# A change to a kernel

A Trainium2 kernel in raw Bass. Each change is traced through the code before it is run; then its result is given, and at the end why.

## The inputs

From the reference program:

~~~python
D_MODEL = 1024
BATCH = 1
SEQ = 512
DEPTH = 1
MEM_LEN = 256
CONV_CH = D_MODEL
CONV_K = 31
DIFF_HEADS = D_MODEL // 128
DIFF_HEAD_DIM = 64
DIFF_V_DIM = 2 * DIFF_HEAD_DIM
DIFF_WIDTH = DIFF_HEADS * DIFF_V_DIM
X_HEADS = 4
X_HEAD_DIM = D_MODEL // X_HEADS
X_WIDTH = X_HEADS * X_HEAD_DIM
N_BRANCH = 3
Q_BLOCK = 128
IN_SIZES = (
    2 * CONV_CH,
    CONV_CH,
    DIFF_WIDTH,
    DIFF_WIDTH,
    DIFF_WIDTH,
    DIFF_WIDTH,
    X_WIDTH,
    X_WIDTH,
    N_BRANCH * D_MODEL,
)
IN_COLS = sum(IN_SIZES)
IN_SPLITS = tuple(int(c) for c in np.cumsum(IN_SIZES)[:-1])
MIX_A = D_MODEL // 2
MIX_B = D_MODEL - MIX_A
CHUNK = 128
A_GROUPS = 4
A_GROUP_DIM = MIX_A // A_GROUPS
B_HEAD_DIM = 64
B_HEADS = MIX_B // B_HEAD_DIM
LORA_W = 64
LORA_A = 64
LORA_G = 160
RWKV_COLS = 3 * MIX_B + LORA_W + LORA_A + LORA_G
IN_COLS_2 = 2 * MIX_A + RWKV_COLS
FFN_HIDDEN = ((8 * D_MODEL + 3 * 256 - 1) // (3 * 256)) * 256
ALPHA = (2 * DEPTH) ** 0.25
LN_EPS = 1e-5
def setup_inputs(seed=0):
    out = dict(first_inputs(seed))
    for name, value in second_inputs(seed + 1).items():
        if name != "x":
            out[name + "_2"] = value
    return out
def setup_inputs(seed=0):
    import zlib
    import numpy as np
    out = dict(_drawn_inputs(seed))
    spreads = {}
    factors = {'mem_norm_g': 8.0,
     'conv_dw_b': 7.106,
     'conv_ln_g': 5.176,
     'conv_ln_b': 31.511,
     'diff_qn_g': 4.538,
     'diff_kn_g': 4.833,
     'lambda_q1': 3.237,
     'lambda_q2': 200.0,
     'diff_subln_g': 4.407,
     'x_qn_g': 8.0,
     'x_kn_g': 8.0,
     'emb_ln_b_2': 2.793,
     'b_ada_2': 4.839,
     'sg_ln_g_2': 29.589,
     'sg_ln_b_2': 64.0,
     'b_s_2': 7.138,
     'w_up_2': 8.0,
     'a0_2': 8.0,
     'a_up_2': 3.065,
     'k_k_2': 182.474,
     'k_a_2': 8.0,
     'r_k_2': 3.428,
     'lnx_g_2': 28.423,
     'lnx_b_2': 64.0,
     'ln1_b_2': 2.82,
     'ln2_b_2': 2.905}
    for name, (base, spread) in spreads.items():
        noise = np.random.default_rng([zlib.crc32(name.encode()), seed]).standard_normal(out[name].shape)
        drawn = base * np.exp(spread * noise) if base else spread * noise
        out[name] = __import__('jax').numpy.asarray(drawn.astype(out[name].dtype))
    for name, factor in factors.items():
        out[name] = (out[name] * factor).astype(out[name].dtype)
    return out
~~~

## The kernel

This version passes the check below. Parts that the changes do not touch are left out, as marked.

~~~python
import math
import numpy as np
import concourse.bass as bass
from concourse import mybir
FP32 = mybir.dt.float32
FP32R = mybir.dt.float32r
ACT = mybir.ActivationFunctionType
ALU = mybir.AluOpType
AX = mybir.AxisListType.X
P = 128
D = 1024
S = 512
M = 256
KT = D // P
TT = S // P
MT = M // P
# ... lines 17 to 25 left out
FFN = ((8 * D + 3 * 256 - 1) // (3 * 256)) * 256
FT = FFN // P
# ... lines 28 to 30 left out
UNIT = 1024
# ... lines 32 to 34 left out
RAW, SPLIT = 4, 3
LEAD = {1: 5, 2: 6}
# ... lines 37 to 61 left out
        for pair in range(KT // 2):
# ... lines 63 to 81 left out
    for half in range(2):
# ... lines 83 to 102 left out
    for half in range(2):
# ... lines 104 to 109 left out
    for half in range(2):
# ... lines 111 to 121 left out
TILES = {"xv": MT, "dv": TT, "w_out": TT, "pv": TT, "w_out_2": TT, "ffn_out": TT}
class Signal:
    def __init__(self, sem, step=1):
        self.sem, self.step, self.count, self.value, self.counting = sem, step, 0, {}, True
    def up(self, *key):
        self.count += self.step
        if self.counting:
            assert key not in self.value, key
            self.value[key] = self.count
        assert self.value[key] == self.count, key
        return self.sem, self.step
    def at(self, *key):
        return self.sem, self.value.get(key, 1) if self.counting else self.value[key]
    def again(self):
        self.count, self.counting = 0, False
class Chain:
    def __init__(self, sem):
        self.sem, self.count = sem, 0
    def up(self):
        self.count += 1
        return self.sem, 1
    def last(self):
        return self.sem, self.count
    def again(self):
        self.count = 0
# ... lines 147 to 149 left out
    def take(self, engine, signal, *key):
        if self.free is not None:
            engine.wait_ge(*self.free[0].at(*self.free[1]))
        self.free = (signal, key)
        return self.ap
# ... lines 155 to 157 left out
    def take(self, engine, use, signal, *key):
        place = self.places[self.uses % len(self.places)]
        self.uses += 1
        assert self.of.get(use, place.ap) is place.ap, use
        self.of[use] = place.ap
        return place.take(engine, signal, *key)
# ... lines 164 to 174 left out
        self.nc, self.at, self.end = nc, at, end
# ... lines 176 to 184 left out
def view(t):
    return t.bitcast(FP32)
# ... lines 187 to 192 left out
def build(nc, dram, out):
    plan = unit_plan()
    index = {entry[0]: n for n, entry in enumerate(plan)}
    weights_of = [n for n, entry in enumerate(plan) if entry[2] != "A"]
    turn_of = {u: n for n, u in enumerate(weights_of)}
# ... lines 198 to 210 left out
    parts = [usable.pair(f"weight{n}", [P, UNIT]) for n in range(SPLIT)]
    scratch = [usable(f"scratch{n}", [P, S]) for n in range(8)]
    ident = usable("ident", [P, P])
# ... lines 214 to 219 left out
    fold = usable("fold", [P, 4, KT])
# ... lines 221 to 231 left out
    h_T = here.pair("h_T", [P, KT, S])
# ... lines 233 to 246 left out
    mem_T = here.pair("mem_T", [P, KT, M])
# ... lines 248 to 256 left out
    x_in = [here(f"x_in{t}", [P, D]) for t in range(TT)]
    here = Map(nc, vx_at, END)
    mem_in = [here(f"mem_in{t}", [P, D]) for t in range(MT)]
    here = Map(nc, cross_at, END)
    distance = here("distance", [P, S])
    bias = [here(f"bias{n}", [P, S]) for n in range(2)]
# ... lines 263 to 272 left out
    x_rows = [second(f"x_rows{t}", [P, D]) for t in range(TT)]
# ... lines 274 to 290 left out
    h2_T = here.pair("h2_T", [P, KT, S])
# ... lines 292 to 306 left out
    h3_T = here.pair("h3_T", [P, KT, S])
    here = Map(nc, const_at, END)
    hidden = [here.pair(f"hidden{n}", [P, S]) for n in range(11)]
# ... lines 310 to 320 left out
    units, stats, side = bank_ring((0, 1, 2)), bank_ring((3,)), bank_ring((4, 5, 6, 7))
# ... lines 322 to 325 left out
    half_places, last_places = bank_ring((0, 1, 2, 3)), bank_ring(range(8))
    places = [Place(t[:, :]) for t in (*scratch, *more)]
    def place_ring(numbers, extra=()):
        rings.append(Ring([places[n] for n in numbers] + [Place(t[:, :]) for t in extra]))
        return rings[-1]
    conv_gate_ring, sq_ring, conv_r_ring = place_ring((0, 1)), place_ring((2, 3, 4)), place_ring((5,))
    silu_ring, norm_ring, norm_ring_q = place_ring((6, 7, 10)), place_ring((8, 9, 0, 1)), place_ring((8, 9))
    x_gate_ring, p_ring, merge_ring = place_ring((0, 1, 2, 3)), place_ring((4, 5, 6, 7)), place_ring((8, 9, 10, 0, 1))
    norm_ring_d, d_gate_ring, o_ring = place_ring((0, 1)), place_ring((2, 3)), place_ring((4,))
    last_merge_ring = place_ring((0, 1), late_gates)
    act_ring = place_ring((0, 1, 2, 3))
    sg_ring, shifted_ring = place_ring((0, 1, 2, 3)), place_ring((), shifted)
    s_ring = place_ring((), (*scratch[5:8], *more))
    s_out_ring, product_ring = place_ring((), scratch[5:7]), place_ring((), scratch[5:8])
    change_ring = place_ring((), scratch[7:8])
    final_ring = place_ring((), (scratch[7], *scratch[0:4]))
    f_logw, f_a, f_sq, f_wall, s_sq, f_total, f_kk = scratch[0:7]
    gate_tiles = {2: scratch[0:2], 5: scratch[5:7]}
    def column(name, n=0):
        at = COLUMN_AT[name] + n
        return columns[:, at:at + 1]
# ... lines 347 to 355 left out
    EPS6, EPS5, EPSG, SHIFT = eps[:, 0:1], eps[:, 1:2], eps[:, 2:3], eps[:, 3:4]
    class Mix:
        def __init__(self, part):
            self.part = part
        def __getitem__(self, key):
            lanes, k, tokens = key
            return y_a[self.part][lanes, k, tokens] if k < FW else y_b[lanes, k - FW, self.part, tokens]
    def head_rows(m):
        return slice((m % 2) * HALF, (m % 2 + 1) * HALF)
    def cut(n, size=P):
        return slice(n * size, (n + 1) * size)
# ... lines 367 to 372 left out
    act_own = chain("act_own")
# ... lines 374 to 378 left out
    product = signal("product")
# ... lines 380 to 389 left out
    turned, turned_hi, turned_lo = signal("turned"), signal("turned_hi"), signal("turned_lo")
# ... lines 391 to 405 left out
    row_ready, row_stat, row_root = signal("row_ready"), signal("row_stat"), signal("row_root")
# ... lines 407 to 416 left out
    hidden_hi, hidden_lo = signal("ffn_hi"), signal("ffn_lo")
    moved = signal("residual_moved")
# ... lines 419 to 421 left out
        progress.update(hi=0, lo=0)
        table[0] = None
    def mm3(pe, o, lhs, rhs, start, stop):
        pe.matmul(o, lhs[0], rhs[0], start=start, stop=False)
        pe.matmul(o, lhs[0], rhs[1], start=False, stop=False)
        return pe.matmul(o, lhs[1], rhs[0], start=False, stop=stop)
    def activate(act, o, i, func, bias=0.0, scale=1.0, accum=None):
        if func in (ACT.Exp, ACT.Ln) and table[0] != LN_EXP:
            act.preload_act_table_set(LN_EXP)
            table[0] = LN_EXP
        elif func not in (ACT.Exp, ACT.Ln, ACT.Copy, ACT.Square, ACT.Identity):
            table[0] = func
        if accum is None:
            return act.activation(o, i, func, bias=bias, scale=scale)
        return act.activation(o, i, func, bias=bias, scale=scale, accum_out=accum)
# ... lines 437 to 439 left out
    def given_back(u):
        label = plan[u][0]
        if label[0] in TILES and label[0] != "ffn_out" and label[-1] == KT // 2 - 1:
            return product.at(*label[:-1], "tile", TILES[label[0]] - 1)
        return product.at(*label)
    def feed_hi(act, count=1):
        for _ in range(count):
            n = progress["hi"]
            if n == len(weights_of):
                return
            progress["hi"] += 1
            u = weights_of[n]
            act.wait_ge(*raw_loaded[u % RAW].at(u))
            if n >= SPLIT:
                act.wait_ge(*given_back(weights_of[n - SPLIT]))
            act.activation(parts[n % SPLIT][0][:, :], raw[u % RAW][:, :], ACT.Copy).then_inc(*weight_hi.up(u))
    def lo_ready(u):
        return weight_lo_pool.at(u) if u in by_pool else weight_lo.at(u)
    def split_lo(engine, u, ready):
        hi, lo = parts[turn_of[u] % SPLIT]
        engine.wait_ge(*weight_hi.at(u))
        engine.tensor_tensor(lo[:, :], raw[u % RAW][:, :], view(hi[:, :]), ALU.subtract).then_inc(*ready.up(u))
    def feed_lo(dve, count=1):
        for _ in range(count):
            while progress["lo"] < len(plan):
                u = progress["lo"]
                progress["lo"] += 1
                slot = raw[u % RAW][:, :]
                if plan[u][2] == "A":
                    _, v, k = plan[u][0]
                    dve.wait_ge(*raw_loaded[u % RAW].at(u))
                    if v == 0 and k == 0:
                        dve.wait_ge(*silu_row_ready.at())
                    dve.scalar_tensor_tensor(out=slot, in0=slot, scalar=1.0, in1=silu_row[:, :], op0=ALU.mult, op1=ALU.mult,
                                             accum_out=mod[:, v, k:k + 1]).then_inc(*ada_done.up(u))
                    continue
                if u not in by_pool:
                    split_lo(dve, u, weight_lo)
                break
# ... lines 479 to 540 left out
        for half in range(2):
# ... lines 542 to 590 left out
    def feature_unit(pe, label, bank, rhs, width=S, mid=None, ready=None):
        u = index[label]
        hi, lo = parts[turn_of[u] % SPLIT]
        pe.wait_ge(*lo_ready(u))
        for k in range(KT):
            if ready:
                pe.wait_ge(*ready(k))
            done = mm3(pe, bank[:, 0:width], (hi[:, cut(k)], lo[:, cut(k)]), (rhs[0][:, k, 0:width], rhs[1][:, k, 0:width]),
                       k == 0, k == KT - 1)
            if k == KT // 2 - 1 and mid:
                mid()
        done.then_inc(*product.up(*label))
    def token_unit(pe, label, pair, out_banks, lhs, bank_of):
        u = index[(*label, pair)]
        hi, lo = parts[turn_of[u] % SPLIT]
        tiles, last = TILES[label[0]], pair == KT // 2 - 1
        pe.wait_ge(*lo_ready(u))
        for t in range(tiles):
            if pair == 0:
                out_banks.append(bank_of(t))
            for j in range(2):
                k = 2 * pair + j
                done = mm3(pe, out_banks[t], (lhs[0][:, k, cut(t)], lhs[1][:, k, cut(t)]),
                           (hi[:, cut(j, 512)], lo[:, cut(j, 512)]), k == 0, k == KT - 1)
            if last:
# ... lines 616 to 646 stand in the diff
        pe_keys(pe)
        for d in range(KT):
            feature_unit(pe, ("proj", 0, d), unit_bank(pe, ("proj", 0, d)), branch,
                         ready=(lambda k: branch_lo.at("conv", k)) if d == 0 else None)
# ... lines 651 to 658 left out
        bank = stats.take(pe, "mean", conv_centred, KT - 1) if n == 0 else stats["mean"]
        pe.wait_ge(*conv_done.at(n))
        done = pe.matmul(bank, ones_all[:, :], conv[:, n, :], start=n == 0, stop=n == KT - 1)
# ... lines 662 to 664 left out
        bank = stats.take(pe, "conv_sq", conv_r) if n == 0 else stats["conv_sq"]
        pe.wait_ge(*conv_sq.at(n))
        pe.matmul(bank, ones_all[:, :], sq_ring["conv", n], start=n == 0, stop=n == KT - 1).then_inc(*conv_summed.up(n))
    def pe_keys(pe):
        def key_sum(h):
            bank = (key_sums if h < 2 else stats).take(pe, ("k_sum", h), norm_r, "xk", h)
            for c in range(2):
# ... lines 672 to 678 stand in the diff
            if i == 2:
                key_sum(0)
                pe_conv_mean(pe, KT - 1)
# ... lines 682 to 686 left out
        for half in range(2):
            out_banks = []
# ... lines 689 to 693 left out
        bank = side.take(pe, ("xs", h, t), expd, "x", h, t)
# ... lines 695 to 701 left out
        bank = side.take(pe, ("xt", h, t), p_lo, "x", h, t)
# ... lines 703 to 707 left out
        bank = side.take(pe, ("xo", h, c), o_gated, "x", h, c)
# ... lines 709 to 715 left out
    def pe_cross(pe):
# ... lines 717 to 749 left out
        for step in range(KT + LEAD[1]):
            if step >= LEAD[1]:
                label = ("proj", 1, step - LEAD[1])
                feature_unit(pe, label, unit_bank(pe, label), branch,
                             ready=(lambda k: branch_lo.at("cross", k)) if step == LEAD[1] else None)
            if step < KT:
                label = ("merge", 1, step)
# ... lines 757 to 775 left out
        bank = side.take(pe, ("dt", h, t), p_lo, "d", h, t)
# ... lines 777 to 781 left out
        bank = side.take(pe, ("do", h), o_normed, h)
# ... lines 783 to 790 left out
        bank = stats.take(pe, ("do", h), o_r, h)
# ... lines 792 to 794 left out
        bank = stats.take(pe, (what, h), norm_r, what, h)
        pe.wait_ge(*norm_sq.at(what, h))
        pe.matmul(bank, ones_head[:, :], norm_ring_d[what, h], start=True, stop=True).then_inc(*norm_sum.up(what, h))
    def pe_differential(pe):
# ... lines 799 to 821 left out
        for h in range(HEADS):
# ... lines 823 to 826 left out
            if h in DV_AT:
                half = DV_AT[h]
                out_banks = []
# ... lines 830 to 843 left out
        for step in range(KT + LEAD[2]):
            if step >= LEAD[2]:
                label = ("proj", 2, step - LEAD[2])
                feature_unit(pe, label, unit_bank(pe, label), branch,
                             ready=(lambda k: branch_lo.at("diff", k)) if step == LEAD[2] else None)
            if step < KT:
                label = ("merge", 2, step)
                feature_unit(pe, label, unit_bank(pe, label), h_T, mid=middle.get(step))
# ... lines 852 to 858 left out
                pe_diff_turn(pe, h - 1, 3)
    def pe_first_out(pe):
# ... lines 861 to 875 stand in the diff
        for n in range(15):
            feature_unit(pe, ("rwkv", n), unit_bank(pe, ("rwkv", n)), h2_T)
            if n in (2, 4, 6, 8):
                t = n // 2 - 1
                bank = side.take(pe, ("sg", t), sg_out, t)
# ... lines 881 to 883 left out
                for g in range(4):
                    done = mm3(pe, bank[:, cut(g)], (v_sg[0][:, cut(g)], v_sg[1][:, cut(g)]),
# ... lines 886 to 889 left out
        bank = wide.take(pe, ("w", f), act_f, f, "log_w")
        pe.matmul(bank, lora_w[0:HALF, cols], lora_in[0:HALF, :], start=True, stop=True).then_inc(*pe_f.up(f, "w"))
        bank = wide.take(pe, ("a", f), act_f, f, "a")
        pe.matmul(bank, lora_w[HALF:P, cols], lora_in[HALF:P, :], start=True, stop=True).then_inc(*pe_f.up(f, "a"))
        yield
        bank = stats.take(pe, ("kk", f), dve_f, f, "clamped")
# ... lines 896 to 900 left out
        bank = stats.take(pe, ("bonus", f), dve_f, f, "bonus")
# ... lines 902 to 915 left out
    def pe_half(pe, f, half):
# ... lines 917 to 920 left out
        tiles = [2 * half, 2 * half + 1]
# ... lines 922 to 931 left out
        bank = wide.take(pe, ("NT", f, half), dve_c, f, half, "N")
# ... lines 933 to 958 left out
        bank = wide.take(pe, ("LkV", f, half), act_c, f, half, "LkV")
# ... lines 960 to 964 left out
        bank = wide.take(pe, ("GH", f, half), act_c, f, half, "GH")
# ... lines 966 to 1002 left out
        bank = wide.take(pe, ("later", f), dve_s, f, "later")
# ... lines 1004 to 1008 left out
        bank = wide.take(pe, ("mean", f), dve_s, f, "centred")
# ... lines 1010 to 1012 left out
        bank = wide.take(pe, ("var", f), act_s, f, "r")
# ... lines 1014 to 1016 left out
        bank = wide.take(pe, ("gate", f), dve_s, f, "y")
# ... lines 1018 to 1037 left out
    def pe_gate_rows(pe, v):
        for half in range(2):
            bank = units.take(pe, ("gate", v, half), gate_row, v, half)
            pe.wait_ge(*diagonal.at(v, half))
            pe.matmul(bank, ones_all[:, :], gate_tiles[v][half][:, :], start=True, stop=True).then_inc(*gate_sum.up(v, half))
    def pe_second_out(pe):
        pe_gate_rows(pe, 2)
        pe.wait_ge(*ya_lo.at(TT - 1))
        pe.wait_ge(*yb_lo.at(FW - 1))
# ... lines 1047 to 1076 stand in the diff
        activate(act, o, log, ACT.Exp, scale=-0.5).then_inc(*got)
    def act_square_rows(act, what, t, source, loaded):
        act.wait_ge(*loaded.at())
# ... lines 1080 to 1089 stand in the diff
    def act_norm_root(act, what, h, bank, o, size, width=S):
        act.wait_ge(*norm_sum.at(what, h))
        act_root(act, o[:, 0:width], bank[:, 0:width], o[:, 0:width], 1.0 / size, EPS6, norm_r.up(what, h))
    def act_branch_hi(act, name, n, source, step):
        act.wait_ge(*step)
        act.activation(branch[0][:, n, :], source, ACT.Copy).then_inc(*branch_hi.up(name, n))
    def act_program(act):
# ... lines 1097 to 1106 stand in the diff
            feed_hi(act)
            act_take(act, ("conv_gate", n), conv_gates[:, n, :], ACT.Silu)
            feed_hi(act)
# ... lines 1110 to 1112 left out
            feed_hi(act)
            if n == 0:
                for t in range(MT):
                    act_square_rows(act, "mem", t, mem_in[t], mem_loaded[t])
                act.wait_ge(*c_loaded.at())
# ... lines 1118 to 1124 stand in the diff
        act_cross(act)
        act_differential(act)
        act_first_out(act)
# ... lines 1128 to 1131 left out
    def act_conv_out(act, n):
        act.wait_ge(*conv_tapped.at(n))
        act.activation(conv[:, n, :], conv_places["conv", n], ACT.Copy).then_inc(*conv_done.up(n))
    def act_keys(act):
        def squares(h):
            for c in range(2):
                o = norm_ring.take(act, ("xk", h, c), norm_lo, "xk", h, c)
                act.wait_ge(*product.at("xk", 2 * h + c))
                act.activation(o[:, 0:M], key_places["xk", 2 * h + c][:, 0:M], ACT.Square).then_inc(*norm_sq.up("xk", h, c))
# ... lines 1141 to 1189 left out
        for half in range(2):
# ... lines 1191 to 1194 left out
    def act_cross(act):
# ... lines 1196 to 1251 left out
        for step in range(KT + LEAD[1]):
# ... lines 1253 to 1257 left out
            if step < KT:
                feed_hi(act)
                label = ("merge", 1, step)
# ... lines 1261 to 1270 left out
    def act_differential(act):
# ... lines 1272 to 1349 left out
        for step in range(KT + LEAD[2]):
# ... lines 1351 to 1366 left out
            if step < KT:
                feed_hi(act)
                label = ("merge", 2, step)
# ... lines 1370 to 1382 left out
            if step == KT:
                act.wait_ge(*product.at("merge", 2, KT - 1))
            for d in Y_AT_STEP.get(step, ()):
                act_y_hi(act, d)
    def act_y_hi(act, d):
        act.wait_ge(*y_added.at(2, d))
# ... lines 1389 to 1412 stand in the diff
            feed_hi(act)
            act_take(act, ("pu", n), u_T[:, n, :], ACT.Gelu_apprx_tanh)
        feed_hi(act, KT // 2)
        for t in range(TT):
            v = sg_ring.take(act, t, sg_lo, t)
            act.wait_ge(*product.at("pv", 0, "tile", t))
            activate(act, v, side["pv", t], ACT.Gelu_apprx_tanh).then_inc(*sg_gelu.up(t))
        for n in range(15):
            feed_hi(act)
            o = shifted_ring.take(act, n, shift_done, n)
            act.wait_ge(*product.at("rwkv", n))
            act.activation(o[:, 1:1 + S], units["rwkv", n], ACT.Copy).then_inc(*taken["act"].up("rwkv", n))
            if n in (0, 2, 4, 6):
# ... lines 1426 to 1430 left out
                act.activation(v_sg[0][:, :], sg_ring[t], ACT.Copy).then_inc(*sg_hi.up(t))
# ... lines 1432 to 1498 left out
    def act_states(act, f):
# ... lines 1500 to 1511 left out
        act.activation(y_b[:, f, 0, :], k_T[:, f, :], ACT.Copy).then_inc(*yb_hi.up(f))
# ... lines 1513 to 1519 left out
    def act_gate_rows(act, v):
        for half in range(2):
            act.wait_ge(*gate_sum.at(v, half))
# ... lines 1523 to 1534 stand in the diff
            act_take(act, ("ffn_g", n), gate, ACT.Silu)
# ... lines 1536 to 1542 stand in the diff
    def mult(dve, o, a, b):
        return dve.tensor_tensor(o, a, b, ALU.mult)
    def fused(dve, o, a, scalar, b, op0, op1):
        return dve.scalar_tensor_tensor(out=o, in0=a, scalar=scalar, in1=b, op0=op0, op1=op1)
# ... lines 1547 to 1556 stand in the diff
    def dve_branch_lo(dve, name, n, source):
        dve_rest(dve, branch[1][:, n, :], source, branch[0][:, n, :], branch_hi.at(name, n)).then_inc(*branch_lo.up(name, n))
    def dve_row_stat(dve, what, t, source, pieces):
        found = spot(ROW_SPOT[what], t, "stats", n=6 * pieces)
        for n in range(pieces):
            dve.bn_stats(found[:, 6 * n:6 * n + 6], source[:, cut(n, 512)]).then_inc(*dve_own.up())
        dve.wait_ge(*dve_own.last())
        dve.bn_aggr(spot(ROW_SPOT[what], t, "mv", n=2), found).then_inc(*row_stat.up(what, t))
    def dve_row_norm(dve, what, t, source, got):
        dve.wait_ge(*row_root.at(what, t))
        dve.tensor_scalar(source, source, spot(ROW_SPOT[what], t, "mv", n=2)[:, 0:1], spot(ROW_SPOT[what], t, "r"), ALU.subtract,
                          ALU.mult).then_inc(*got)
    def dve_program(dve):
# ... lines 1570 to 1578 stand in the diff
            dve.wait_ge(*product.at("conv_a", n))
            mult(dve, u_pad[n % 2][:, PAD:PAD + S], units["conv_a", n], conv_gate_ring[n]).then_inc(*taken["dve"].up("conv_a", n))
            if n == 1:
                for t in range(MT):
                    dve_root_rows(dve, "mem", t, mem_in[t])
            dve_taps(dve, n)
        dve_keys(dve)
        for d in range(KT):
            feed_lo(dve)
            dve.wait_ge(*taken["act"].at("merge", 0, d))
            dve.wait_ge(*product.at("proj", 0, d))
# ... lines 1590 to 1596 left out
        dve_ffn(dve)
    def dve_taps(dve, n):
        def weight(j):
# ... lines 1600 to 1606 stand in the diff
        for j in range(1, CONV_K):
            dve.wait_ge(*dve_own.last())
            done = fused(dve, o, u[:, j:j + S], weight(j), o, ALU.mult, ALU.add)
            done.then_inc(*(dve_own.up() if j < CONV_K - 1 else conv_tapped.up(n)))
            if j in (7, 15, 23):
# ... lines 1612 to 1618 stand in the diff
                dve.wait_ge(*conv_mean.at())
            fused(dve, conv[:, n, :], stats["mean"], -1.0 / D, conv[:, n, :], ALU.mult, ALU.add).then_inc(*conv_centred.up(n))
        def key_full(h):
            dve.wait_ge(*norm_r.at("xk", h))
            for c in (1, 0):
                fused(dve, norm_ring["xk", h, c][:, 0:M], key_places["xk", 2 * h + c][:, 0:M], column("x_kn_g", c),
                      norm_ring["xk", h, 0][:, 0:M], ALU.mult, ALU.mult).then_inc(*taken["dve"].up("xk", 2 * h + c))
# ... lines 1626 to 1663 left out
        for half in range(2):
# ... lines 1665 to 1885 left out
    def dve_fold(dve):
        dve.wait_ge(*ada_done.at(index["ada", 5, KT - 1]))
# ... lines 1888 to 1890 left out
        dve.wait_ge(*dve_own.last())
        for n, (gain, shift, shift_v) in enumerate((("emb_ln_g_2", "emb_ln_b_2", 0), ("ln1_g_2", "ln1_b_2", 3))):
            fused(dve, fold[:, 2 * n, :], mod[:, shift_v + 1, :], 1.0, vector_columns(gain), ALU.add, ALU.mult).then_inc(
                *dve_own.up())
            fused(dve, fold[:, 2 * n + 1, :], mod[:, shift_v + 1, :], 1.0, vector_columns(shift), ALU.add, ALU.mult).then_inc(
                *dve_own.up())
        dve.wait_ge(*dve_own.last())
        dve.tensor_tensor(fold[:, 1, :], fold[:, 1, :], mod[:, 0, :], ALU.add).then_inc(*dve_own.up())
        dve.tensor_tensor(fold[:, 3, :], fold[:, 3, :], mod[:, 3, :], ALU.add).then_inc(*fold_ready.up())
    def dve_first_out(dve):
        dve_y_lo(dve, KT - 1)
        dve_fold(dve)
        def residual(t, half):
            if half == 0:
                dve.wait_ge(*again_loaded[t].at())
            dve.wait_ge(*product.at("w_out", half, "tile", t))
# ... lines 1907 to 1934 stand in the diff
            feed_lo(dve)
            for half in range(2):
                dve_gain_rows(dve, "emb", n, half, rows).then_inc(*moved.up("emb", n, half))
        feed_lo(dve, KT // 2)
        for n in range(15):
            feed_lo(dve)
            p, change = shifted_ring[n], change_ring.take(dve, n, shift_done, n)
            dve.wait_ge(*taken["act"].at("rwkv", n))
            dve.tensor_tensor(change, p[:, 0:S], p[:, 1:1 + S], ALU.subtract).then_inc(*dve_own.up())
# ... lines 1944 to 1947 left out
            dve.wait_ge(*dve_own.last())
            fused(dve, target, change, column("mu_shift_2", n), p[:, 1:1 + S], ALU.mult, ALU.add).then_inc(*shift_done.up(n))
# ... lines 1950 to 1982 left out
        dve.tensor_tensor(f_logw[:, :], f_total[:, :], f_logw[:, :], ALU.subtract).then_inc(*dve_f.up(f, "before"))
# ... lines 1984 to 2025 left out
    def dve_half(dve, f, half):
        LM, X, Y, W = work[half]
        P_T, Z = chunk_state[f % 2]
        tiles = [2 * half, 2 * half + 1]
# ... lines 2030 to 2112 left out
    def dve_diagonals(dve, v):
        for half in range(2):
            for n in range(4):
                k = 4 * half + n
                done = dve.tensor_scalar(gate_tiles[v][half][:, cut(n)], ident[:, :], mod[:, v, k:k + 1], None, ALU.mult)
                if n == 3:
                    done.then_inc(*diagonal.up(v, half))
    def dve_residual(dve, what, t, half, bank, gate, o):
        mult(dve, o, bank, gate[:, :]).then_inc(*moved.up(what, t, half))
        dve.wait_ge(*moved.at(what, t, half))
        rows_half = x_rows[t][:, cut(half, 512)]
        return fused(dve, rows_half, rows_half, ALPHA, o, ALU.mult, ALU.add)
    def dve_second_out(dve):
        def residual(t, half):
            dve.wait_ge(*gate_row.at(2, half))
            dve.wait_ge(*product.at("w_out_2", half, "tile", t))
# ... lines 2129 to 2148 stand in the diff
            if n:
                dve_hidden_lo(dve, n - 1)
            feed_lo(dve)
# ... lines 2152 to 2162 stand in the diff
                dve.wait_ge(*gate_row.at(5, half))
                dve.wait_ge(*product.at("ffn_out", FT - 1, "tile", t, half))
                o = final_ring.take(dve, ("ffn", t, half), row_ready, "x3", t, half)
                dve_residual(dve, "ffn", t, half, last_places["ffn", t, half], gate_tiles[5][half], o).then_inc(
                    *row_ready.up("x3", t, half))
            dve.wait_ge(*row_ready.at("x3", t, 1))
            dve_row_stat(dve, "ln2", t, x_rows[t], 2)
# ... lines 2170 to 2172 left out
    def dve_hidden_lo(dve, n):
        dve_rest(dve, hidden[n][1][:, :], act_ring["ffn", n], hidden[n][0][:, :], hidden_hi.at(n)).then_inc(*hidden_lo.up(n))
    def dve_last_rows(dve, t):
        dve_row_norm(dve, "ln2", t, x_rows[t][:, :], row_ready.up("ln2", t))
        dve.wait_ge(*row_ready.at("ln2", t))
        dve.wait_ge(*rows_loaded.at("ln2", 1, 1))
        for half in range(2):
            dve_gain_rows(dve, "ln2", t, half, ln_rows).then_inc(*row_ready.up("ln2", t, half))
# ... lines 2181 to 2243 left out
        at = COLUMN_AT[name]
# ... lines 2245 to 2272 left out
~~~

## The check

Each version is built for the chip and then run in the instruction-level simulator with its race detector on. The run must end, and the outputs must be finite and agree with the reference within bounds. A version can fail by a data race, a semaphore race, a deadlock, NaN or inf, wrong values, a read of memory that it has not written, or a refusal by the build. The simulator fills memory that was never written with NaN and refuses most reads of bytes that still belong to an earlier tile.

## Change 1, to the kernel above

~~~diff
--- before.py
+++ after.py
@@ -616,31 +616,53 @@
                 done.then_inc(*product.up(*label, "tile", t))
         if not last:
             done.then_inc(*product.up(*label, pair))
+    def token_rows(pe, label, out_banks, lhs, turn):
+        last = KT // 2 - 1
+        for t in range(TT):
+            for pair in range(1, last + 1):
+                if t == 0:
+                    pe.wait_ge(*lo_ready(index[(*label, pair)]))
+                hi, lo = parts[turn_of[index[(*label, pair)]] % SPLIT]
+                for j in range(2):
+                    k = 2 * pair + j
+                    done = mm3(pe, out_banks[t], (lhs[0][:, k, cut(t)], lhs[1][:, k, cut(t)]),
+                               (hi[:, cut(j, 512)], lo[:, cut(j, 512)]), False, k == KT - 1)
+                if pair == last:
+                    done.then_inc(*product.up(*label, "tile", t))
+                elif t == TT - 1:
+                    done.then_inc(*product.up(*label, pair))
+            if t == 2:
+                turn()
     def unit_bank(pe, label):
         return units.take(pe, label, taken[TAKEN_BY[label[0]]], *label)
-    def pe_turn_rows(pe, what, tiles, count):
-        for k in range(KT):
-            pe_turn_rows_at(pe, what, tiles, count, k)
     def turn_places(what):
         return mem_places if what == "mem" else side
-    def pe_turn_rows_at(pe, what, tiles, count, k):
-        bank = turn_places(what).take(pe, (what, k), turned_lo, what, k)
-        for t in range(count):
-            if k == 0:
-                pe.wait_ge(*row_ready.at(what, t))
-            done = pe.transpose(bank[:, cut(t)], tiles[t][:, cut(k)], ident[:, :])
-        done.then_inc(*turned.up(what, k))
+    def turned_bank(what, g, k):
+        return turn_places(what)[what, g, k // 2][:, cut(k % 2, M)]
+    def turned_columns(g):
+        return cut(g, M)
+    def pe_turn_pair(pe, what, tiles, g, pair):
+        turn_places(what).take(pe, (what, g, pair), turned_lo, what, g, 2 * pair + 1)
+        for k in (2 * pair, 2 * pair + 1):
+            for n in range(2):
+                if k == 0:
+                    pe.wait_ge(*row_ready.at(what, 2 * g + n))
+                done = pe.transpose(turned_bank(what, g, k)[:, cut(n)], tiles[2 * g + n][:, cut(k)], ident[:, :])
+            done.then_inc(*turned.up(what, g, k))
+    def pe_turn_group(pe, what, tiles, g):
+        for pair in range(KT // 2):
+            pe_turn_pair(pe, what, tiles, g, pair)
     def pe_program(pe):
         pe.wait_ge(*consts.at())
-        pe_turn_rows(pe, "x", x_in, TT)
-        pe.wait_ge(*turned_lo.at("x", KT - 1))
+        pe_turn_group(pe, "x", x_in, 0)
+        pe_turn_group(pe, "x", x_in, 1)
         for n in range(KT):
-            feature_unit(pe, ("conv_b", n), unit_bank(pe, ("conv_b", n)), h_T)
+            feature_unit(pe, ("conv_b", n), unit_bank(pe, ("conv_b", n)), h_T,
+                         ready=(lambda k: turned_lo.at("x", 1, k)) if n == 0 else None)
             feature_unit(pe, ("conv_a", n), unit_bank(pe, ("conv_a", n)), h_T)
             feature_unit(pe, ("conv_gate", n), unit_bank(pe, ("conv_gate", n)), h_T)
             if 2 <= n < 6:
-                for k in (2 * n - 4, 2 * n - 3):
-                    pe_turn_rows_at(pe, "mem", mem_in, MT, k)
+                pe_turn_pair(pe, "mem", mem_in, 0, n - 2)
             feature_unit(pe, ("merge", 0, n), unit_bank(pe, ("merge", 0, n)), h_T)
             if n:
                 pe_conv_mean(pe, n - 1)
@@ -672,7 +694,7 @@
                 pe.wait_ge(*norm_sq.at("xk", h, c))
                 done = pe.matmul(bank[:, 0:M], ones_all[:, :], norm_ring["xk", h, c][:, 0:M], start=c == 0, stop=c == 1)
             done.then_inc(*norm_sum.up("xk", h))
-        pe.wait_ge(*turned_lo.at("mem", KT - 1))
+        pe.wait_ge(*turned_lo.at("mem", 0, KT - 1))
         for i in range(KT):
             bank = key_places.take(pe, ("xk", i), taken["dve"], "xk", i)
             feature_unit(pe, ("xk", i), bank, mem_T, M)
@@ -861,15 +883,16 @@
         for half in range(2):
             places = side if half == 0 else half_places
             out_banks = []
-            for pair in range(KT // 2):
+            for pair in range(KT // 2) if half == 0 else (0,):
                 if half == 0:
                     pe.wait_ge(*y_lo.at(2 * pair + 1))
                 token_unit(pe, ("w_out", half), pair, out_banks, h_T, lambda t: places.take(pe, ("w_out", half, t), row_ready, "x1", t, half))
+        token_rows(pe, ("w_out", 1), out_banks, h_T, lambda: pe_turn_group(pe, "emb", x_rows, 0))
     def pe_second_in(pe):
-        pe_turn_rows(pe, "emb", x_rows, TT)
-        pe.wait_ge(*turned_lo.at("emb", KT - 1))
+        pe_turn_group(pe, "emb", x_rows, 1)
         for n in range(4):
-            feature_unit(pe, ("pu", n), unit_bank(pe, ("pu", n)), h2_T)
+            feature_unit(pe, ("pu", n), unit_bank(pe, ("pu", n)), h2_T,
+                         ready=(lambda k: turned_lo.at("emb", 1, k)) if n == 0 else None)
         out_banks = []
         for pair in range(KT // 2):
             token_unit(pe, ("pv", 0), pair, out_banks, h2_T, lambda t: side.take(pe, ("pv", t), sg_gelu, t))
@@ -1047,30 +1070,40 @@
         for half in range(2):
             places = side if half == 0 else half_places
             out_banks = []
-            for pair in range(KT // 2):
+            for pair in range(KT // 2) if half == 0 else (0,):
                 token_unit(pe, ("w_out_2", half), pair, out_banks, (Mix(0), Mix(1)), lambda t: places.take(pe, ("w_out_2", half, t), moved, "mix", t, half))
+        token_rows(pe, ("w_out_2", 1), out_banks, (Mix(0), Mix(1)), lambda: pe_turn_group(pe, "ln1", x_rows, 0))
     def pe_ffn(pe):
-        pe_turn_rows(pe, "ln1", x_rows, TT)
-        pe.wait_ge(*turned_lo.at("ln1", KT - 1))
+        pe_turn_group(pe, "ln1", x_rows, 1)
         for n in range(FT):
-            feature_unit(pe, ("ffn_g", n), unit_bank(pe, ("ffn_g", n)), h3_T)
+            if n == 10:
+                pe_gate_rows(pe, 5)
+            feature_unit(pe, ("ffn_g", n), unit_bank(pe, ("ffn_g", n)), h3_T,
+                         ready=(lambda k: turned_lo.at("ln1", 1, k)) if n == 0 else None)
             feature_unit(pe, ("ffn_u", n), unit_bank(pe, ("ffn_u", n)), h3_T)
-        pe_gate_rows(pe, 5)
-        out_banks = {(t, half): last_places.take(pe, ("ffn", t, half), moved, "ffn", t, half)
-                     for t in range(TT) for half in range(2)}
-        for n in range(FT):
+        out_banks = {}
+        for n in range(FT - SPLIT):
             u = index["ffn_out", n]
             hi, lo = parts[turn_of[u] % SPLIT]
             pe.wait_ge(*lo_ready(u))
             pe.wait_ge(*hidden_lo.at(n))
             for t in range(TT):
                 for half in range(2):
+                    if n == 0:
+                        out_banks[t, half] = last_places.take(pe, ("ffn", t, half), moved, "ffn", t, half)
                     done = mm3(pe, out_banks[t, half], (hidden[n][0][:, cut(t)], hidden[n][1][:, cut(t)]),
-                               (hi[:, cut(half, 512)], lo[:, cut(half, 512)]), n == 0, n == FT - 1)
-                    if n == FT - 1:
-                        done.then_inc(*product.up("ffn_out", n, "tile", t, half))
-            if n < FT - 1:
-                done.then_inc(*product.up("ffn_out", n))
+                               (hi[:, cut(half, 512)], lo[:, cut(half, 512)]), n == 0, False)
+            done.then_inc(*product.up("ffn_out", n))
+        for t in range(TT):
+            for half in range(2):
+                for n in range(FT - SPLIT, FT):
+                    if t == 0 and half == 0:
+                        pe.wait_ge(*lo_ready(index["ffn_out", n]))
+                        pe.wait_ge(*hidden_lo.at(n))
+                    hi, lo = parts[turn_of[index["ffn_out", n]] % SPLIT]
+                    done = mm3(pe, out_banks[t, half], (hidden[n][0][:, cut(t)], hidden[n][1][:, cut(t)]),
+                               (hi[:, cut(half, 512)], lo[:, cut(half, 512)]), False, n == FT - 1)
+                done.then_inc(*product.up("ffn_out", FT - 1, "tile", t, half))
     def act_root(act, o, i, log, scale, bias, got):
         activate(act, log, i, ACT.Ln, bias=bias, scale=scale).then_inc(*act_own.up())
         act.wait_ge(*act_own.last())
@@ -1080,10 +1113,10 @@
         activate(act, junk[:, :], source[:, :], ACT.Square, accum=spot(what, "sq", t)).then_inc(*act_own.up())
         act.wait_ge(*act_own.last())
         act_root(act, spot(what, "r", t), spot(what, "sq", t), spot(what, "ln", t), 1.0 / D, EPS6, rooted.up(what, t))
-    def act_turned(act, what, hi, gain, k, width):
-        act.wait_ge(*turned.at(what, k))
-        activate(act, hi[:, k, 0:width], turn_places(what)[what, k][:, 0:width], ACT.Copy, scale=column(gain, k)).then_inc(
-            *turned_hi.up(what, k))
+    def act_turned(act, what, hi, gain, g, k):
+        act.wait_ge(*turned.at(what, g, k))
+        activate(act, hi[:, k, turned_columns(g)], turned_bank(what, g, k), ACT.Copy, scale=column(gain, k)).then_inc(
+            *turned_hi.up(what, g, k))
     def act_take(act, label, o, func):
         act.wait_ge(*product.at(*label))
         activate(act, o, units[label], func).then_inc(*taken["act"].up(*label))
@@ -1097,10 +1130,12 @@
         act.wait_ge(*consts.at())
         for t in range(TT):
             act_square_rows(act, "x", t, x_in[t], x_loaded[t])
-        feed_hi(act, SPLIT)
         act.wait_ge(*columns_loaded.at())
-        for k in range(KT):
-            act_turned(act, "x", h_T[0], "norm_g", k, S)
+        for g in range(2):
+            for k in range(KT):
+                act_turned(act, "x", h_T[0], "norm_g", g, k)
+                if k == KT - 1 or g and k == KT // 2:
+                    feed_hi(act)
         for n in range(KT):
             feed_hi(act)
             act_take(act, ("conv_b", n), conv_gate_ring.take(act, n, taken["dve"], "conv_a", n), ACT.Sigmoid)
@@ -1118,7 +1153,7 @@
                 activate(act, silu_row[:, :], silu_row[:, :], ACT.Silu).then_inc(*silu_row_ready.up())
             if 2 <= n < 6:
                 for k in (2 * n - 4, 2 * n - 3):
-                    act_turned(act, "mem", mem_T[0], "mem_norm_g", k, M)
+                    act_turned(act, "mem", mem_T[0], "mem_norm_g", 0, k)
         act_conv_out(act, KT - 1)
         act_keys(act)
         feed_hi(act, KT)
@@ -1389,24 +1424,32 @@
         act.activation(h_T[0][:, d, :], y_T[:, d, :], ACT.Copy).then_inc(*y_hi.up(d))
     def act_first_out(act):
         act_y_hi(act, KT - 1)
-        feed_hi(act, KT)
+        feed_hi(act, KT - SPLIT)
     def act_row_root(act, what, t, eps_column):
         act.wait_ge(*row_stat.at(what, t))
         act_root(act, spot(ROW_SPOT[what], t, "r"), spot(ROW_SPOT[what], t, "mv", n=2)[:, 1:2], spot(ROW_SPOT[what], t, "ln"), 1.0, eps_column,
                  row_root.up(what, t))
-    def act_modulated(act, what, hi, n, k):
-        full = act_ring.take(act, (what, k), turned_lo, what, k)
-        act.wait_ge(*turned.at(what, k))
-        activate(act, full, side[what, k], ACT.Identity, bias=fold[:, 2 * n + 1, k:k + 1], scale=fold[:, 2 * n, k:k + 1]).then_inc(
-            *act_own.up())
+    def act_modulated(act, what, hi, n, g, k):
+        full = act_ring.take(act, (what, g, k), turned_lo, what, g, k)[:, 0:M]
+        act.wait_ge(*turned.at(what, g, k))
+        activate(act, full, turned_bank(what, g, k), ACT.Identity, bias=fold[:, 2 * n + 1, k:k + 1],
+                 scale=fold[:, 2 * n, k:k + 1]).then_inc(*act_own.up())
         act.wait_ge(*act_own.last())
-        act.activation(hi[:, k, :], full, ACT.Copy).then_inc(*turned_hi.up(what, k))
+        act.activation(hi[:, k, turned_columns(g)], full, ACT.Copy).then_inc(*turned_hi.up(what, g, k))
+    def act_rows(act, what, hi, n):
+        for t in range(TT):
+            act_row_root(act, what, t, EPS5)
+            if t == 2:
+                for k in range(KT):
+                    act_modulated(act, what, hi, n, 0, k)
+        feed_hi(act)
+        for k in range(KT):
+            act_modulated(act, what, hi, n, 1, k)
+            if k in (KT // 2, KT - 1):
+                feed_hi(act)
     def act_second_in(act):
-        for t in range(TT):
-            act_row_root(act, "emb", t, EPS5)
         act.wait_ge(*fold_ready.at())
-        for k in range(KT):
-            act_modulated(act, "emb", h2_T[0], 0, k)
+        act_rows(act, "emb", h2_T[0], 0)
         act.wait_ge(*ws_kept.at())
         act.activation(w_sp[0][:, :], w_s[:, :], ACT.Copy).then_inc(*wsp_hi.up())
         for n in range(4):
@@ -1523,12 +1566,9 @@
             act.activation(gate_tiles[v][half][:, :], units["gate", v, half], ACT.Copy).then_inc(*gate_row.up(v, half))
     def act_second_out(act):
         act_gate_rows(act, 2)
-        feed_hi(act, KT)
+        feed_hi(act, KT - SPLIT)
     def act_ffn(act):
-        for t in range(TT):
-            act_row_root(act, "ln1", t, EPS5)
-        for k in range(KT):
-            act_modulated(act, "ln1", h3_T[0], 1, k)
+        act_rows(act, "ln1", h3_T[0], 1)
         for n in range(FT):
             feed_hi(act)
             gate = act_ring.take(act, ("ffn", n), hidden_lo, n)
@@ -1536,7 +1576,8 @@
             feed_hi(act)
             act.wait_ge(*taken["dve"].at("ffn_u", n))
             act.activation(hidden[n][0][:, :], gate, ACT.Copy).then_inc(*hidden_hi.up(n))
-        act_gate_rows(act, 5)
+            if n == 9:
+                act_gate_rows(act, 5)
         feed_hi(act, FT)
         for t in range(TT):
             act_row_root(act, "ln2", t, EPS5)
@@ -1547,10 +1588,10 @@
     def dve_rest(dve, o, full, hi, step):
         dve.wait_ge(*step)
         return dve.tensor_tensor(o, full, view(hi), ALU.subtract)
-    def dve_turned(dve, what, pair, gain, k, width):
-        dve.wait_ge(*turned_hi.at(what, k))
-        fused(dve, pair[1][:, k, 0:width], turn_places(what)[what, k][:, 0:width], column(gain, k), view(pair[0][:, k, 0:width]), ALU.mult,
-              ALU.subtract).then_inc(*turned_lo.up(what, k))
+    def dve_turned(dve, what, pair, gain, g, k):
+        dve.wait_ge(*turned_hi.at(what, g, k))
+        fused(dve, pair[1][:, k, turned_columns(g)], turned_bank(what, g, k), column(gain, k),
+              view(pair[0][:, k, turned_columns(g)]), ALU.mult, ALU.subtract).then_inc(*turned_lo.up(what, g, k))
     def dve_root_rows(dve, what, t, source):
         dve.wait_ge(*rooted.at(what, t))
         dve.tensor_scalar(source[:, :], source[:, :], spot(what, "r", t), None, ALU.mult).then_inc(*row_ready.up(what, t))
@@ -1570,9 +1611,11 @@
         dve.wait_ge(*columns_loaded.at())
         for t in range(TT):
             dve_root_rows(dve, "x", t, x_in[t])
-        feed_lo(dve, SPLIT)
-        for k in range(KT):
-            dve_turned(dve, "x", h_T, "norm_g", k, S)
+        for g in range(2):
+            for k in range(KT):
+                dve_turned(dve, "x", h_T, "norm_g", g, k)
+                if k == KT - 1 or g and k == KT // 2:
+                    feed_lo(dve)
         for n in range(KT):
             feed_lo(dve)
             dve.wait_ge(*taken["act"].at("conv_b", n))
@@ -1600,7 +1643,7 @@
             return column("conv_dw", j * KT + n)
         u = u_pad[n % 2]
         if n == 0:
-            dve.wait_ge(*turned_lo.at("x", KT - 1))
+            dve.wait_ge(*turned_lo.at("x", 1, KT - 1))
         o = conv_places.take(dve, ("conv", n), conv_done, n)
         dve.wait_ge(*taken["dve"].at("conv_a", n))
         dve.tensor_scalar(o, u[:, 0:S], weight(0), column("conv_dw_b", n), ALU.mult, ALU.add).then_inc(*dve_own.up())
@@ -1612,7 +1655,7 @@
                 feed_lo(dve)
             if j == 24 and 2 <= n < 6:
                 for k in (2 * n - 4, 2 * n - 3):
-                    dve_turned(dve, "mem", mem_T, "mem_norm_g", k, M)
+                    dve_turned(dve, "mem", mem_T, "mem_norm_g", 0, k)
     def dve_keys(dve):
         def centre(n):
             if n == 0:
@@ -1907,28 +1950,36 @@
             bank = side["w_out", 0, t] if half == 0 else half_places["w_out", 1, t]
             rows_half = x_rows[t][:, cut(half, 512)]
             dve.tensor_tensor(rows_half, rows_half, bank, ALU.add).then_inc(*row_ready.up("x1", t, half))
+            return row_ready.at("x1", t, half)
         feed_lo(dve, 4)
         for t in range(TT):
             residual(t, 0)
-        feed_lo(dve, 4)
+        feed_lo(dve, KT // 2 - SPLIT)
+        dve_rows(dve, "emb", h2_T, lambda t: residual(t, 1))
+    def dve_modulated(dve, what, pair, g, k):
+        dve_rest(dve, pair[1][:, k, turned_columns(g)], act_ring[what, g, k][:, 0:M], pair[0][:, k, turned_columns(g)],
+                 turned_hi.at(what, g, k)).then_inc(*turned_lo.up(what, g, k))
+    def dve_rows(dve, what, pair, residual):
         for t in range(TT):
-            residual(t, 1)
-            dve.wait_ge(*row_ready.at("x1", t, 1))
-            dve_row_stat(dve, "emb", t, x_rows[t], 2)
-            if t:
-                dve_row_norm(dve, "emb", t - 1, x_rows[t - 1][:, :], row_ready.up("emb", t - 1))
-        dve_row_norm(dve, "emb", TT - 1, x_rows[TT - 1][:, :], row_ready.up("emb", TT - 1))
-    def dve_modulated(dve, what, pair, k):
-        dve_rest(dve, pair[1][:, k, :], act_ring[what, k], pair[0][:, k, :], turned_hi.at(what, k)).then_inc(
-            *turned_lo.up(what, k))
+            dve.wait_ge(*residual(t))
+            dve_row_stat(dve, what, t, x_rows[t], 2)
+            dve_row_norm(dve, what, t, x_rows[t][:, :], row_ready.up(what, t))
+            if t == 2:
+                for k in range(KT // 2):
+                    dve_modulated(dve, what, pair, 0, k)
+        for k in range(KT // 2, KT):
+            dve_modulated(dve, what, pair, 0, k)
+        feed_lo(dve)
+        for k in range(KT):
+            dve_modulated(dve, what, pair, 1, k)
+            if k in (KT // 2, KT - 1):
+                feed_lo(dve)
     def dve_gain_rows(dve, what, t, half, gains):
         rows_half = x_rows[t][:, cut(half, 512)]
         mult(dve, rows_half, rows_half, gains[half][:, :]).then_inc(*dve_own.up())
         dve.wait_ge(*dve_own.last())
         return dve.tensor_tensor(rows_half, rows_half, gains[2 + half][:, :], ALU.add)
     def dve_second_in(dve):
-        for k in range(KT):
-            dve_modulated(dve, "emb", h2_T, k)
         dve_rest(dve, w_sp[1][:, :], w_s[:, :], w_sp[0][:, :], wsp_hi.at()).then_inc(*wsp_lo.up())
         dve.wait_ge(*rows_loaded.at("emb", 1, 1))
         for n in range(4):
@@ -2129,20 +2180,13 @@
             bank = side["w_out_2", 0, t] if half == 0 else half_places["w_out_2", 1, t]
             o = product_ring.take(dve, ("mix", t, half), row_ready, "x2", t, half)
             dve_residual(dve, "mix", t, half, bank, gate_tiles[2][half], o).then_inc(*row_ready.up("x2", t, half))
+            return row_ready.at("x2", t, half)
         feed_lo(dve, 4)
         for t in range(TT):
             residual(t, 0)
-        feed_lo(dve, 4)
-        for t in range(TT):
-            residual(t, 1)
-            dve.wait_ge(*row_ready.at("x2", t, 1))
-            dve_row_stat(dve, "ln1", t, x_rows[t], 2)
-            if t:
-                dve_row_norm(dve, "ln1", t - 1, x_rows[t - 1][:, :], row_ready.up("ln1", t - 1))
-        dve_row_norm(dve, "ln1", TT - 1, x_rows[TT - 1][:, :], row_ready.up("ln1", TT - 1))
+        feed_lo(dve, KT // 2 - SPLIT)
+        dve_rows(dve, "ln1", h3_T, lambda t: residual(t, 1))
     def dve_ffn(dve):
-        for k in range(KT):
-            dve_modulated(dve, "ln1", h3_T, k)
         dve.wait_ge(*rows_loaded.at("ln1", 1, 1))
         for n in range(FT):
             feed_lo(dve)
@@ -2152,11 +2196,12 @@
             dve.wait_ge(*taken["act"].at("ffn_g", n))
             dve.wait_ge(*product.at("ffn_u", n))
             mult(dve, act_ring["ffn", n], units["ffn_u", n], act_ring["ffn", n]).then_inc(*taken["dve"].up("ffn_u", n))
+            if n == 8:
+                dve_diagonals(dve, 5)
             if 2 <= n < 6:
                 for half in range(2):
                     dve_gain_rows(dve, "ln1", n - 2, half, ln_rows).then_inc(*moved.up("ln1", n - 2, half))
         dve_hidden_lo(dve, FT - 1)
-        dve_diagonals(dve, 5)
         feed_lo(dve, FT)
         for t in range(TT):
             for half in range(2):
~~~

### Trace

**Step 1. Hunks in order.**
- `token_rows` is new: PE, pairs 1..3 of half 1 run tile by tile, with `turn()` after tile 2.
- Turns are now by group g (two row tiles, 256 columns), with two k per bank: `turned_bank`, `pe_turn_pair`, `pe_turn_group`.
- `pe_program`: "x" goes in two groups, `conv_b 0` waits per k, and "mem" goes by pairs.
- `pe_keys`: the key is renamed to `("mem", 0, KT - 1)`.
- `pe_first_out`, `pe_second_in`, `pe_second_out` and the start of `pe_ffn`: group 0 is turned inside the output projection, group 1 after it.
- `pe_ffn`: gate rows 5 move to n == 10, and the last three `ffn_out` units run tile by tile.
- ACT: `act_turned`, `act_modulated` and the new `act_rows` (group 0 after root 2); feeds become 5 + 3; gate rows 5 move to n == 9.
- DVE: `dve_turned`, `dve_modulated`, `dve_rows`; feeds are split; diagonals 5 move to n == 8.

**Step 2. Do the weight slots suffice in `token_rows`?** SPLIT = 3 and pairs 1, 2, 3 are held together. Feeding pair 3 waits `given_back` of pair 0, which `token_unit` raises by `done.then_inc(*product.up(*label, pair))`. The next feeds wait pairs 1 and 2 (raised at t = 3) and `"tile", 3`. ACT feeds 5, then 3 in `act_rows` after root 3, and 5 + 3 = 8 is the old total. DVE feeds 4 + 1 + 3 = 8. Loads of `raw` are left out. The printed counts agree.

**Step 3. Start-up.** In `k == KT - 1 or g and k == KT // 2`, g = 0 feeds once (k = 7) and g = 1 twice (k = 4, 7), three in all, as before. PE group 1 pair p waits `turned_lo("x", 0, 2p+1)`, which DVE raises in its g = 0 loop. `conv_b 0` waits `turned_lo("x", 1, k)`. That count exceeds every g = 0 count on the same semaphore, so both column halves are covered.

**Step 4. Can `act_rows`, `dve_rows` and PE lock each other?**
- PE after tile 2 turns group 0 into four banks of `side`, needing `row_ready` 0 and 1, which DVE gives at t = 0 and 1. Then it computes tile 3.
- ACT writes k = 0..3, and k = 4..7 need `turned_lo` 0..3.
- DVE does k = 0..3 after norm 2, before `residual(3)`.
- ACT can then finish k = 7 and reach root 3, which norm 3 awaits. DVE then does k = 4..7.

No cycle appears here; DVE's k = 0..3 before norm 3 is what prevents it.

**Step 5. Two k in one PSUM bank.** `turned_bank` returns `[:, cut(k % 2, M)]` of bank `k // 2`. PE raises `turned(0)` after two transposes, then writes columns 256..511 of the same bank for k = 1. ACT, waiting only `turned(what, g, 0)`, reads columns 0..255 of that bank. Nothing orders that read against the k = 1 transposes. ACT reading k = 1 and DVE reading k = 0 in `dve_turned` are likewise unordered. The PSUM page of the Trainium skill states that a TensorE write with a ScalarE access, and even two reads by ScalarE and VectorE, collide on one bank and quadrant at disjoint columns too. Previously each k had its own bank. This is an unordered bank conflict, present from the first "x" pair. Whether the simulator's detector works by bank or by byte is not shown, so the remaining places are traced by bytes.

**Step 6. Who owns the bytes of `act_ring` during "ln1"?** `places` is built from `(*scratch, *more)`, so `act_ring = place_ring((0, 1, 2, 3))` is scratch[0..3]. The printed table is `gate_tiles = {2: scratch[0:2], 5: scratch[5:7]}`. Gate row 2, half 1, therefore lies in scratch[1]. It is read by `dve_residual(dve, "mix", t, half, bank, gate_tiles[2][half], o)` for t = 0..3. That read is not registered in any `Place`, so `act_ring.take` does not wait for it.

Before the change, ACT took all four ln1 roots before its first modulated write. Root 3 waits `row_stat(3)`, after `residual(3, 1)`, so every gate read was over. The move to `if t == 2` removes that wait.

**Step 7. Run it by hand.**
- ACT finishes root 2 and waits `turned("ln1", 0, k)`, which PE raises before tile 3.
- Eight takes over four places cover scratch[1] twice, one use in k = 0..3 and one in k = 4..7, each writing `[:, 0:M]`, 256 of 512 columns.
- The first write is consumed by `dve_modulated`, then DVE runs `residual(3, 1)` and reads all 512 columns of scratch[1]. Columns 0..255 now hold modulated activations in place of the gate. DVE waits those `turned_hi`, so this is an ordered but wrong read.
- The second write waits `turned_lo` of the first use, PE's `turned` and ACT's own work. DVE has raised that `turned_lo` before `residual(3, 1)`.
- `residual(3, 1)` waits only `gate_row`, the product of tile 3 and its ring place.

ACT's second write and DVE's `mult(dve, o, bank, gate[:, :])` read of scratch[1] have no wait between them in either direction. This is a race on the same bytes, whatever the bank rule.

**Step 8. Does "emb" have the same clash?** Its residual adds `bank` to `rows_half` with no gate tile. Earlier registered users of scratch[0..3] are awaited through `Place.free`. Nothing printed clashes.

**Step 9. FFN gate rows 5.** scratch[5:7] last served `product_ring` in "mix", whose reads precede `dve_ffn` on DVE. Diagonals come at n = 8, PE sums before `ffn_g 10`, and ACT copies after its n = 9 hidden copy. PE's two `units.take` calls wait earlier `taken` counts. This place closes.

**Step 10. Last three `ffn_out` units.** FT = 22. Units 19, 20 and 21 fill three slots. Feeding 21 waits `product("ffn_out", 18)`, still raised because `range(FT - SPLIT)` ends at 18. The per-tile increments keep the key `FT - 1, "tile"`. This closes.

**Step 11. Weighing.** The bank sharing of step 5 comes first in time and is a conflict by the hardware rule. The scratch[1] overlap of steps 6 and 7 is independent of it and lies in overlapping bytes. It yields both a race and wrong gate columns for row tile 3. With the race detector on, the unordered access should be reported before the output comparison. The forecast is a data race, with wrong values as the next possibility.

Verdict before the run: it fails with a data race (chance of passing: 4 in 100).

### Result

The version failed with a data race.

~~~text
PsumBankConflict: PSUM bank conflict (core 0): Activation READ(bank4) and the earlier PE WRITE(bank4) both use PSUM bank 4, partitions 0-31, and nothing orders them: the earlier instruction is PE instruction #4 and engine Activation is only synchronized with PE instructions through #2.
Prior Instruction I-6990 :  PE Matmult out=[dt.float32@bank4_set+384:[[512, 128], [1, 128]]] in=[dt.float32@ident_67_set:[[128, 128], [1, 128]], dt.float32@x_in1_105_set+128:[[1024, 128], [1, 128]]] start_tensor_calc=True stop_tensor_calc=True is_transpose=True tile_size=(128, 128) tile_position=(0, 0)  update:S[turned]++1
Current Instruction I-854 : ACT Activation wait:S[turned]>=1 out=[dt.float32r@h_T_hi_79_set:[[4096, 128], [1, 256]]] in=[dt.float32@bank4_set:[[512, 128], [1, 256]], 0, dt.float32@columns_70_set:[[418, 128], [1, 1]], 0] func=ActivationFunctionType.Copy  update:S[turned_hi]++1
~~~

## Trying a fix

Step 5: after PE #2, `turned`>=1 lets ACT read bank 4 while PE #4 writes +384. ACT must await the pair's odd k, and DVE ACT's second read. Steps 6 and 7 hold too: both group-0 loops must follow `residual(3, 1)`, whose gate is scratch[1].

~~~diff
--- before.py
+++ after.py
@@ -1115,5 +1115,5 @@
         act_root(act, spot(what, "r", t), spot(what, "sq", t), spot(what, "ln", t), 1.0 / D, EPS6, rooted.up(what, t))
     def act_turned(act, what, hi, gain, g, k):
-        act.wait_ge(*turned.at(what, g, k))
+        act.wait_ge(*turned.at(what, g, k | 1))
         activate(act, hi[:, k, turned_columns(g)], turned_bank(what, g, k), ACT.Copy, scale=column(gain, k)).then_inc(
             *turned_hi.up(what, g, k))
@@ -1432,5 +1432,5 @@
     def act_modulated(act, what, hi, n, g, k):
         full = act_ring.take(act, (what, g, k), turned_lo, what, g, k)[:, 0:M]
-        act.wait_ge(*turned.at(what, g, k))
+        act.wait_ge(*turned.at(what, g, k | 1))
         activate(act, full, turned_bank(what, g, k), ACT.Identity, bias=fold[:, 2 * n + 1, k:k + 1],
                  scale=fold[:, 2 * n, k:k + 1]).then_inc(*act_own.up())
@@ -1440,5 +1440,5 @@
         for t in range(TT):
             act_row_root(act, what, t, EPS5)
-            if t == 2:
+            if t == TT - 1:
                 for k in range(KT):
                     act_modulated(act, what, hi, n, 0, k)
@@ -1590,5 +1590,5 @@
         return dve.tensor_tensor(o, full, view(hi), ALU.subtract)
     def dve_turned(dve, what, pair, gain, g, k):
-        dve.wait_ge(*turned_hi.at(what, g, k))
+        dve.wait_ge(*turned_hi.at(what, g, k | 1))
         fused(dve, pair[1][:, k, turned_columns(g)], turned_bank(what, g, k), column(gain, k),
               view(pair[0][:, k, turned_columns(g)]), ALU.mult, ALU.subtract).then_inc(*turned_lo.up(what, g, k))
@@ -1965,5 +1965,5 @@
             dve_row_stat(dve, what, t, x_rows[t], 2)
             dve_row_norm(dve, what, t, x_rows[t][:, :], row_ready.up(what, t))
-            if t == 2:
+            if t == TT - 1:
                 for k in range(KT // 2):
                     dve_modulated(dve, what, pair, 0, k)
~~~

Each shared bank now passes from PE's two transposes to ACT's two reads, then DVE's, then back to PE through the odd `turned_lo`. Root 3 implies every gate read is over. Group 0 fits four banks, so PE reaches tile 3 without ACT. Semaphore counts stay. New risk: DVE's k = 4 wait now lies behind an ACT feed at start-up, and left-out raw loads or memory maps may hide another fault; a pass is likelier than not. Chance of passing: 77 in 100.

The patched version passed the check.

The run confirms that the patched version passes the simulator's check; it was not run on a chip. The patch cures the bank conflict, but adds more order than needed: it gives up modulating group 0 before root 3, also for "emb".

"both group-0 loops must follow" is false: step 8 finds no such clash for "emb", and a ring without scratch[1] is another place to mend "ln1". "then DVE's" holds only for "x" and "mem"; elsewhere DVE reads `act_ring`. "without ACT" is false: `row_ready` 0 and 1 need ACT's roots. No run tested a hunk alone.

## Why change 1 failed

A TensorE write and a ScalarE access to one bank and quadrant need an order between them even when their bytes are disjoint; this comes from the message and the PSUM page of the Trainium skill. Before change 1, `pe_turn_rows_at` took one bank per k.

A chip would be harmed if the accesses overlap in time: the PSUM page gives `PSUM_COLLISION`, mostly wrong data for colliding reads, and status 1004.

The trace in hindsight. The forecast was right, and by the reported cause. Step 5 decided it and holds.

The result settles step 5's open doubt: the check works by bank, since +384 lies outside the columns read.

The second fault, steps 6 and 7, was not reported, because the run stopped earlier; it was not run alone. The code supports it. The patched version does not have it: ACT's group 0 writes come after root 3, which waits `row_stat` 3, and DVE raises that after `residual(3, 1)`. The DVE loop had to move as well: at t == 2 it would wait for ACT writes that now come after root 3, and the two would lock.

Step 2 left the `raw` loads open. The pass shows no deadlock from them.

To carry over. When a change packs two pieces into one PSUM bank, check that any two accesses by different engines to the same bank and quadrant are ordered, two reads by ScalarE and VectorE included. Either one may come first: the reader may wait for the last TensorE write, or the later write may wait for the read. When it moves ring writes earlier, check direct readers of the same tiles that the ring does not register.
